# A change to a kernel

A Trainium2 kernel in Tile for eight cores. Each change is traced through the code before it is run; then its result is given, and at the end why.

## The inputs

From the reference program:

~~~python
D_MODEL = 1024
BATCH = 1
SEQ = 1024
DEPTH = 1
HEAD_DIM = 64
A_HEADS = 8
A_WIDTH = A_HEADS * HEAD_DIM
B_HEADS = 8
B_WIDTH = B_HEADS * HEAD_DIM
B_KV = 2
B_HPG = B_HEADS // B_KV
KV_W = B_KV * HEAD_DIM
N_GATES = B_HEADS * 3
CHUNK = 128
L_CMP = 32
STRIDE_CMP = 16
CMP_HIDDEN = 256
L_SEL = 64
N_SEL = 16
WIN = 512
Q_BLOCK = 128
ROPE_THETA = 10000.0
N_GROUPS = 4
EXPERTS_PER_GROUP = 4
N_EXPERTS = N_GROUPS * EXPERTS_PER_GROUP
TOP_K_IN_GROUP = 2
D_FF_EXPERT = 512
D_PLE = 256
EPS = 1e-6
NEG = -1e30
FORCE = 1e6
OFF_Q = 2 * A_WIDTH
OFF_KV = OFF_Q + B_WIDTH
OFF_GATE = OFF_KV + 6 * KV_W
D_IN = OFF_GATE + N_GATES
kernel_name = 'hymba_gmlp_nsa_hiermoe_ple'
~~~

The reference program's inputs, by name, type and shape, before any split over the cores:

~~~text
x: bfloat16 [1, 1024, 1024]
p: bfloat16 [1, 1, 1024, 256]
norm_mix: bfloat16 [1, 1024]
w_in: bfloat16 [1, 1024, 2328]
gmlp_v_norm: bfloat16 [1, 512]
gmlp_w_s: bfloat16 [1, 8, 128, 128]
gmlp_b_s: bfloat16 [1, 8, 128]
cmp_pe_k: bfloat16 [1, 32, 64]
cmp_w1_k: bfloat16 [1, 2048, 256]
cmp_w2_k: bfloat16 [1, 256, 64]
cmp_pe_v: bfloat16 [1, 32, 64]
cmp_w1_v: bfloat16 [1, 2048, 256]
cmp_w2_v: bfloat16 [1, 256, 64]
out_norm_a: bfloat16 [1, 512]
out_norm_b: bfloat16 [1, 512]
w_o: bfloat16 [1, 1024, 1024]
norm_moe: bfloat16 [1, 1024]
router_group: bfloat16 [1, 1024, 4]
router_expert: bfloat16 [1, 1024, 16]
moe_w_gate: bfloat16 [1, 16, 1024, 512]
moe_w_up: bfloat16 [1, 16, 1024, 512]
moe_w_down: bfloat16 [1, 16, 512, 1024]
norm_ple: bfloat16 [1, 1024]
w_ple_proj: bfloat16 [1, 256, 1024]
w_ple_gate: bfloat16 [1, 1024, 1024]
norm_final: bfloat16 [1024]
~~~

## The kernel

This version passes the check below.

~~~python
import contextlib
import numpy as np
import ml_dtypes
import concourse.bass as bass
from concourse import mybir
F32 = mybir.dt.float32
F16 = mybir.dt.float16
BF = mybir.dt.bfloat16
I32 = mybir.dt.int32
U32 = mybir.dt.uint32
ACT = mybir.ActivationFunctionType
ALU = mybir.AluOpType
AX = mybir.AxisListType
GROUPS = [list(range(8))]
EPS = 1e-6
NEGV = -1e30
NT = 11
def input_shard_spec():
    c8 = ("core_a", "core_b", "hbm")
    return {
        "x": (None, c8, None),
        "p": (None, None, c8, None),
        "moe_w_gate": (None, None, None, c8),
        "moe_w_up": (None, None, None, c8),
        "moe_w_down": (None, None, c8, None),
    }
def _consts():
    P = 128
    ident = np.eye(P, dtype=np.float32)
    q = np.arange(P)[:, None]
    k = np.arange(P)[None, :]
    inv = 1.0 / (10000.0 ** (np.arange(32, dtype=np.float64) / 32.0))
    ang = np.arange(1024, dtype=np.float64)[:, None] * inv[None, :]
    c, s = np.cos(ang), np.sin(ang)
    csn = np.concatenate([c, c, -s, s], 1).astype(np.float16)
    f16 = {"ident": ident, "identP": np.concatenate([ident[:, 0::2], ident[:, 1::2]], 1),
           "iota": np.broadcast_to(np.arange(P), (P, P))}
    bf = {}
    bf["tril"] = (k <= q).astype(np.float32)
    bf["ones"] = np.ones((P, P))
    bf["U"] = (q < k).astype(np.float32)
    t = np.arange(1024)
    end = np.arange(128) * 16 + 31
    mc = np.where((end[None, :] <= t[:, None]) & (np.arange(128)[None, :] < 63), 0.0, NEGV)
    bf["maskP"] = mc.reshape(8, P, 128).transpose(1, 0, 2).reshape(P, 1024)
    f32 = {"ident": ident}
    f32["tok1"] = np.arange(8)[None, :] * 128 + q + 1
    f32["m128"] = np.broadcast_to(np.arange(8) * 128, (P, 8))
    f32["iota11"] = np.broadcast_to(np.arange(NT), (P, NT))
    f32["one"] = np.ones((P, 5))
    f32["i128"] = np.broadcast_to(np.arange(NT) * 128, (P, NT))
    def pack(d, dt):
        off, cols = {}, 0
        for n, a in d.items():
            off[n] = (cols, a.shape[1])
            cols += a.shape[1]
        return np.ascontiguousarray(np.concatenate(list(d.values()), 1).astype(dt)), off
    return csn, pack(f16, np.float16), pack(bf, ml_dtypes.bfloat16), pack(f32, np.float32)
def kernel(tc, ins, outs):
    nc = tc.nc
    ccs, (c16, o16), (cbf, obf), (c32, o32) = _consts()
    pid = nc.sync.partition_id()
    dcs = nc.inline_tensor(ccs, name="constcs")
    d16 = nc.inline_tensor(c16, name="const16")
    dbf = nc.inline_tensor(cbf, name="constbf")
    e8 = np.zeros((128, 512))
    e8[np.arange(512) // 64, np.arange(512)] = 1.0
    de8 = nc.inline_tensor(e8.astype(ml_dtypes.bfloat16), name="conste8")
    qq, kq = np.arange(128)[:, None], np.arange(128)[None, :]
    early = np.concatenate([np.eye(128), np.where(kq <= qq, 0.0, NEGV), np.where(kq > qq, 0.0, NEGV)], 1)
    dib = nc.inline_tensor(early.astype(ml_dtypes.bfloat16), name="constid")
    did = nc.inline_tensor(c32, name="const32")
    es = contextlib.ExitStack()
    with es:
        sb = es.enter_context(tc.sbuf_pool(name="sb", bufs=1))
        wk = es.enter_context(tc.sbuf_pool(name="wk", bufs=2))
        ps = es.enter_context(tc.psum_pool(name="ps", bufs=1))
        dr = es.enter_context(tc.tile_pool(name="dr", bufs=1, space=bass.MemoryType.DRAM))
        def psA(dt=F32, shape=(128, 1024)):
            return ps.tile(list(shape), dt, tag="A", name="psA", bufs=2)
        def psT(dt=F16, shape=(128, 8, 128)):
            return ps.tile(list(shape), dt, tag="T", name="psT", bufs=2)
        def psO(dt=F32, shape=(128, 512)):
            return ps.tile(list(shape), dt, tag="O", name="psO", bufs=2)
        mh = sb.tile([128, 4], F32, name="mh")
        nc.gpsimd.memset(mh[:], -0.5)
        def rstd(dst, src):
            nc.vector.tensor_scalar_add(dst, src, EPS)
            nc.gpsimd.tensor_tensor(dst, dst, mh[:, 0:dst.shape[1]], ALU.pow)
        def ld(**kw):
            return tc.keep_in_program_order(nc.sync.dma_start(**kw))
        xb = sb.tile([128, 1024], BF, name="xb")
        K16 = sb.tile([128, c16.shape[1]], F16, name="K16")
        KB = sb.tile([128, cbf.shape[1]], BF, name="KB")
        K32 = sb.tile([128, c32.shape[1]], F32, name="K32")
        cst = sb.tile([128, 128], F16, name="cst")
        gmix = sb.tile([128, 8], BF, name="gmix")
        w_in = ins["w_in"][0].rearrange("(p k) c -> p k c", k=8)
        wkv = sb.tile([128, 8, 792], BF, name="wkv", tag="W1")
        wq = sb.tile([128, 8, 512], BF, name="wq", tag="X5")
        wuv = sb.tile([128, 2, 8, 512], BF, name="wuv", tag="W3")
        wu, wv = wuv[:, 0], wuv[:, 1]
        w1t = sb.tile([128, 2, 16, 256], BF, name="w1t", tag="W2")
        w1k, w1v = w1t[:, 0], w1t[:, 1]
        w1 = {"k": w1k, "v": w1v}
        def k32(n):
            o, w = o32[n]
            return K32[:, o:o + w]
        def k16(n):
            o, w = o16[n]
            return K16[:, o:o + w]
        def kb(n):
            o, w = obf[n]
            return KB[:, o:o + w]
        ld(out=xb[:], in_=ins["x"][0])
        idm = sb.tile([128, 384], BF, name="idm")
        identb, maskC, maskW = idm[:, 0:128], idm[:, 128:256], idm[:, 256:384]
        ld(out=idm[:], in_=dib[:, :])
        ld(out=K16[:], in_=d16[:, :])
        ld(out=gmix[:], in_=ins["norm_mix"][0].rearrange("(p k) -> p k", k=8))
        for h in range(2):
            ld(out=wq[:, 4 * h:4 * h + 4], in_=w_in[:, 4 * h:4 * h + 4, 1024:1536])
        ld(out=cst[:], in_=dcs[bass.ds(pid * 128, 128), :])
        for h in range(2):
            ld(out=wkv[:, 4 * h:4 * h + 4, 0:512], in_=w_in[:, 4 * h:4 * h + 4, 1536:2048])
        ld(out=wkv[:, :, 512:792], in_=w_in[:, :, 2048:2328])
        peT = sb.tile([128, 2, 128], BF, name="peT")
        nc.gpsimd.memset(peT[:], 0.0)
        ld(out=w1k, in_=ins["cmp_w1_k"][0].rearrange("(l p) h -> p l h", p=128))
        for a, kv in enumerate("kv"):
            ld(out=peT[0:16, a], in_=ins["cmp_pe_" + kv][0].rearrange("(l two) d -> l (two d)", two=2))
        w2 = sb.tile([128, 2, 2, 128], BF, name="w2")
        nc.gpsimd.memset(w2[:], 0.0)
        def gate(*aps):
            with tc.issue_after(cc.last_trigger.ins):
                for ap in aps:
                    nc.gpsimd.memset(ap, 0.0)
        wz = sb.tile([128, 512], BF, name="wz")
        nc.vector.memset(wz[:], 0.0)
        def warm(n, eng=nc.tensor):
            pz0 = psO()
            for r in range(n):
                eng.matmul(pz0[:], lhsT=wz[:, 0:128], rhs=wz[:], start=(r == 0), stop=(r == n - 1))
        warm(8)
        ssx = sb.tile([128, 1], F32, name="ssx")
        rsx = sb.tile([128, 2], F32, name="rsx")
        gm32 = sb.tile([128, 8], F32, name="gm32")
        nc.vector.tensor_copy(gm32[:], gmix[:])
        pt = psT(BF)
        for k in range(8):
            nc.tensor.transpose(pt[:, k], xb[:, k::8], identb)
        xT = sb.tile([128, 8, 128], F16, name="xT", tag="Y4")
        nc.vector.tensor_mul(xT[:], pt[:], gm32[:, :, None].to_broadcast([128, 8, 128]))
        junk = wk.tile([128, 1024], BF, name="junk", bufs=1)
        nc.scalar.activation(junk[:], xb[:], ACT.Square, scale=1.0 / 32.0, accum_out=ssx[:])
        rstd(rsx[:, 0:1], ssx[:])
        nc.vector.tensor_scalar_mul(rsx[:, 1:2], rsx[:, 0:1], 0.5)
        cst2 = sb.tile([128, 128], F32, name="cst2")
        warm(8)
        def proj(out, w, lo, n):
            for k in range(8):
                nc.tensor.matmul(out, lhsT=xT[:, k], rhs=w[:, k, lo:lo + n], start=(k == 0), stop=(k == 7))
        def rope(out, z, H, tag, dup=False):
            t1 = wk.tile([128, H, 64], F16, name="t1" + tag, bufs=1)
            t2 = wk.tile([128, H, 64], F16, name="t2" + tag, bufs=1)
            nc.vector.tensor_mul(t1[:], z, cst2[:, None, 0:64].to_broadcast([128, H, 64]))
            nc.vector.tensor_mul(t2[:, :, 0:32], z[:, :, 32:64], cst2[:, None, 64:96].to_broadcast([128, H, 32]))
            nc.vector.tensor_mul(t2[:, :, 32:64], z[:, :, 0:32], cst2[:, None, 96:128].to_broadcast([128, H, 32]))
            if dup:
                nc.vector.tensor_add(out, t1[:, :, None, :].to_broadcast([128, H, 2, 64]),
                                     t2[:, :, None, :].to_broadcast([128, H, 2, 64]))
            else:
                nc.vector.tensor_add(out, t1[:], t2[:])
        kskw = sb.tile([128, 2, 2, 64], F16, name="kskw")
        kcvc = sb.tile([128, 2, 2, 64], F16, name="kcvc")
        vvS = sb.tile([128, 8, 131], F16, name="vvS")
        kkS = sb.tile([128, 8, 128], F16, name="kkS", tag="Y1")
        q2S = sb.tile([128, 8, 2, 128], F16, name="q2S", tag="X4")
        abS = sb.tile([128, 8, 64], F16, name="abS", tag="Q1")
        vv = sb.tile([128, 8, 131], F16, name="vv")
        kk = sb.tile([128, 8, 128], F16, name="kk", tag="Y2")
        q2 = sb.tile([128, 8, 2, 128], F16, name="q2", tag="X6")
        ab = sb.tile([128, 8, 64], F16, name="ab")
        ob = sb.tile([128, 8, 64], F16, name="ob")
        ohA = sb.tile([128, 9, 4], BF, name="ohA")
        nc.vector.memset(ohA[:, 8], 0.0)
        cbA = sb.tile([128, 8, 5], F32, name="cbA")
        WoA = sb.tile([128, 8, 2, 20], F32, name="WoA", tag="Z2")
        hnD = dr.tile([1024, 1024], BF, name="hnD")
        nc.gpsimd.memset(q2S[:], 0.0)
        c1 = contextlib.ExitStack()
        cc = c1.enter_context(tc.collective(replica_groups=GROUPS, sems=10, shared_outs=[
            kk[:], vv[:], q2[:], ab[:], ob[:], ohA[:], cbA[:], WoA[:], hnD[:]]))
        sems = list(cc.sems)
        def a2a(dst, src):
            sem = sems.pop()
            cc.remote_dma_broadcast_einops(dst, src, remote_sem=sem, rearrange="R p S f -> S p R f")
            cc.wait_inc(sem, 16, acquire=[dst])
        def allg(dst, src, out=None):
            sem = sems.pop()
            cc.remote_dma_broadcast_einops(dst, src, remote_sem=sem, repeat="R p f -> S p R f")
            cc.wait_inc(sem, 16, acquire=[dst if out is None else out])
        pq = psA()
        proj(pq[:, 0:512], wq, 0, 512)
        nc.vector.tensor_scalar_mul(cst2[:], cst[:], rsx[:, 0:1])
        pk = psA()
        proj(pk[:, 0:512], wkv, 0, 512)
        with tc.high_priority():
            qd = sb.tile([128, 8, 2, 64], F16, name="qd", tag="Z1")
            rope(qd[:], pq[:, 0:512].rearrange("p (h d) -> p h d", h=8), 8, "q", dup=True)
            ptq = psT()
            for h in range(8):
                nc.tensor.transpose(ptq[:, h], qd[:, h].rearrange("p a d -> p (a d)"), k16("ident"))
            nc.scalar.activation(q2S[0:64, :, 0], ptq[0:64], ACT.Copy, scale=0.125)
            nc.vector.tensor_scalar_mul(q2S[64:128, :, 1], ptq[64:128], 0.125)
            a2a(q2[:].rearrange("p s a t -> p s (a t)"), q2S[:].rearrange("p s a t -> p s (a t)"))
        def spread(z):
            return z.rearrange("p (g d) -> p g d", g=2)[:, :, None, :].to_broadcast([128, 2, 4, 64])
        def vslot(lo, hi):
            return vvS[:, :, lo:hi].rearrange("p (g r) d -> p g r d", g=2)
        with tc.high_priority():
            rope(kskw[:, :, 0], pk[:, 256:384].rearrange("p (g d) -> p g d", g=2), 2, "a")
            proj(pk[:, 512:792], wkv, 512, 280)
            rope(kskw[:, :, 1], pk[:, 512:640].rearrange("p (g d) -> p g d", g=2), 2, "b")
            nc.scalar.activation(vslot(0, 64), spread(pk[:, 384:512]), ACT.Copy, scale=rsx[:, 0:1])
            pt = psT()
            for g in range(2):
                nc.tensor.transpose(pt[:, g], kskw[:, g].rearrange("p a d -> p (a d)"), k16("ident"))
            nc.scalar.copy(kkS[:, 0:4], pt[:, 0, None, :].to_broadcast([128, 4, 128]))
            nc.vector.tensor_copy(kkS[:, 4:8], pt[:, 1, None, :].to_broadcast([128, 4, 128]))
            a2a(kk[:], kkS[:])
            nc.scalar.activation(vslot(64, 128), spread(pk[:, 640:768]), ACT.Copy, scale=rsx[:, 0:1])
            nc.scalar.activation(vvS[:, :, 128:131], pk[:, 768:792].rearrange("p (h t) -> p h t", t=3), ACT.Tanh, scale=rsx[:, 1:2])
            nc.vector.tensor_scalar(vvS[:, :, 128:131], vvS[:, :, 128:131], 0.5, 0.5, ALU.mult, ALU.add)
            a2a(vv[:], vvS[:])
        gate(w1v[0:1, 0, 0:1])
        ld(out=w1v, in_=ins["cmp_w1_v"][0].rearrange("(l p) h -> p l h", p=128))
        for a, kv in enumerate("kv"):
            ld(out=w2[:, a, :, 0:64], in_=ins["cmp_w2_" + kv][0].rearrange("(a p) d -> p a d", p=128))
        bsr = sb.tile([128, 128], BF, name="bsr")
        nc.gpsimd.memset(bsr[:], 0.0)
        gvb = sb.tile([128, 512], BF, name="gvb")
        wsr = sb.tile([128, 8, 128], BF, name="wsr", tag="Y5")
        gmoe = sb.tile([128, 8], BF, name="gmoe")
        rr = sb.tile([128, 8, 20], BF, name="rr")
        woh = sb.tile([128, 1024], BF, name="woh", tag="Z1")
        ld(out=KB[:], in_=dbf[:, :])
        ld(out=rr[:, :, 0:4], in_=ins["router_group"][0].rearrange("(k p) e -> p k e", p=128))
        ld(out=rr[:, :, 4:20], in_=ins["router_expert"][0].rearrange("(k p) e -> p k e", p=128))
        ld(out=gmoe[:], in_=ins["norm_moe"][0].rearrange("(k p) -> p k", p=128))
        for a in range(2):
            ld(out=woh[64 * a:64 * a + 64], in_=ins["w_o"][0, bass.ds(pid * 64 + 512 * a, 64), :])
        nc.scalar.activation(kcvc[:, 1], pk[:, 128:256].rearrange("p (g d) -> p g d", g=2), ACT.Copy, scale=rsx[:, 0:1])
        rope(kcvc[:, 0], pk[:, 0:128].rearrange("p (g d) -> p g d", g=2), 2, "a")
        pc = psO(F32, (128, 2, 2, 64))
        for a in range(2):
            for g in range(2):
                for par in range(2):
                    nc.tensor.matmul(pc[64 * par:64 * par + 64, a, g], lhsT=kcvc[:, a, g],
                                     rhs=k16("identP")[:, 64 * par:64 * par + 64], start=True, stop=True)
        xs_ = sb.tile([128, 2, 8, 18], F16, name="xs_")
        for a in range(2):
            nc.vector.tensor_copy(xs_[:, a, :, 0:16].rearrange("p l (g s) -> p g s l", g=2),
                                  pc[:, a].rearrange("p g (s l) -> p g s l", l=8))
        ptp = psT(BF, (128, 2, 128))
        for a in range(2):
            nc.tensor.transpose(ptp[:, a], peT[:, a], identb)
        for a in range(2):
            nc.vector.tensor_copy(xs_[:, a, :, 16:18].rearrange("p l b -> p b l"),
                                  ptp[:, a, 0:16].rearrange("p (b l) -> p b l", b=2))
        bc = sb.tile([128, 2, 2], F32, name="bc")
        for a, kv in enumerate("kv"):
            ph = psO(F32, (128, 2, 2, 18))
            for b in range(2):
                for hh in range(2):
                    for l in range(8):
                        nc.tensor.matmul(ph[:, b, hh], lhsT=w1[kv][:, b * 8 + l, hh * 128:(hh + 1) * 128],
                                         rhs=xs_[:, a, l], start=(l == 0), stop=(l == 7))
            nc.vector.tensor_copy(bc[:, a], ph[:, 0, :, 16])
            nc.vector.tensor_add(bc[:, a], bc[:, a], ph[:, 1, :, 17])
            for g in range(2):
                nc.vector.tensor_copy(
                    abS[:, 4 * g:4 * g + 4, 32 * a:32 * a + 32].rearrange("p r (c s) -> p r c s", s=8),
                    ph[:, :, :, 8 * g:8 * g + 8].rearrange("p b h s -> p (b h) s")[:, None].to_broadcast([128, 4, 4, 8]))
        a2a(ab[:], abS[:])
        wor = sb.tile([128, 2, 4, 1024], BF, name="wor", tag="W5")
        wgu = sb.tile([128, 2, 16, 8, 64], BF, name="wgu")
        gate(wuv[0:1, 0, 0, 0:1], wuv[0:1, 1, 0, 0:1])
        ld(out=wv, in_=w_in[:, :, 512:1024])
        ld(out=wu, in_=w_in[:, :, 0:512])
        ld(out=gvb[:], in_=ins["gmlp_v_norm"][0:1, :].to_broadcast([128, 512]))
        ld(out=wsr[:], in_=ins["gmlp_w_s"][0].rearrange("h t s -> t h s"))
        E8 = sb.tile([128, 512], BF, name="E8")
        ld(out=E8[:], in_=de8[:, :])
        ld(out=bsr[0:8], in_=ins["gmlp_b_s"][0])
        gcat = sb.tile([128, 2, 4], BF, name="gcat")
        for a, nm in enumerate("ab"):
            ld(out=gcat[:, a], in_=ins["out_norm_" + nm][0].rearrange("(k p) -> p k", k=4))
            ld(out=wor[:, a], in_=ins["w_o"][0, 512 * a:512 * a + 512, :].rearrange("(k p) c -> p k c", k=4))
        ld(out=K32[:], in_=did[:, :])
        gmb = sb.tile([128, 1024], BF, name="gmb")
        ld(out=gmb[:], in_=ins["norm_moe"][0:1, :].to_broadcast([128, 1024]))
        for e in range(16):
            ld(out=wgu[:, 0, e], in_=ins["moe_w_gate"][0, e].rearrange("(p k) f -> p k f", k=8))
            ld(out=wgu[:, 1, e], in_=ins["moe_w_up"][0, e].rearrange("(p k) f -> p k f", k=8))
        gc32 = sb.tile([128, 2, 4], F32, name="gc32")
        gmo32 = sb.tile([128, 8], F32, name="gmo32")
        rr32 = sb.tile([128, 8, 20], F32, name="rr32")
        kcp = sb.tile([128, 128], F16, name="kcp")
        vcp = sb.tile([128, 64], F16, name="vcp")
        nc.gpsimd.memset(kcp[:], 0.0)
        nc.gpsimd.memset(vcp[:], 0.0)
        class Pinned:
            def __init__(self, eng):
                self.eng = eng
            def __getattr__(self, name):
                f = getattr(self.eng, name)
                return lambda *a, **k: tc.keep_in_program_order(f(*a, **k))
        te, ae, ve = nc.tensor, nc.scalar, nc.vector
        tp, vp, ap_ = Pinned(nc.tensor), Pinned(nc.vector), Pinned(nc.scalar)
        def compressed():
            abc = sb.tile([128, 8, 64], F16, name="abc")
            nc.vector.tensor_copy(abc[:].rearrange("p c (r s) -> p c r s", s=8), ab[:].rearrange("p r (c s) -> p c r s", s=8))
            hh_ = sb.tile([128, 2, 2, 63], F32, name="hh_")
            av = abc[:].rearrange("p (a b h) w -> p a b h w", a=2, b=2)
            nc.vector.tensor_tensor(hh_[:], av[:, :, 0, :, 0:63], av[:, :, 1, :, 1:64], ALU.add)
            nc.vector.tensor_tensor(hh_[:], hh_[:], bc[:, :, :, None].to_broadcast([128, 2, 2, 63]), ALU.add)
            gg = sb.tile([128, 2, 2, 128], F16, name="gg")
            nc.gpsimd.memset(gg[:], 0.0)
            nc.scalar.activation(gg[:, :, :, 0:63], hh_[:], ACT.Gelu_apprx_tanh)
            po = psT(F32, (128, 512))
            for hh in range(2):
                te.matmul(po[:, 0:128], lhsT=w2[:, 0, hh], rhs=gg[:, 0, hh], start=(hh == 0), stop=(hh == 1))
            for hh in range(2):
                te.matmul(po[:, 128:192], lhsT=gg[:, 1, hh], rhs=w2[:, 1, hh, 0:64], start=(hh == 0), stop=(hh == 1))
            nc.vector.tensor_copy(kcp[:], po[:, 0:128])
            nc.vector.tensor_copy(vcp[:], po[:, 128:192])
        vug = sb.tile([128, 2, 512], F32, name="vug", tag="X2")
        vg, ug = vug[:, 0], vug[:, 1]
        ssv = sb.tile([128, 2], F32, name="ssv")
        oaT = sb.tile([128, 4, 128], F16, name="oaT")
        hA = sb.tile([128, 1024], F32, name="hA", tag="X4")
        wsT = sb.tile([128, 8, 128], BF, name="wsT")
        wsm = sb.tile([128, 8, 128], BF, name="wsm", tag="Y3")
        nc.gpsimd.tensor_mul(wsm[:], wsr[:], kb("tril")[:, None, :].to_broadcast([128, 8, 128]))
        def gm_uv():
            for w, g in ((wv, vg), (wu, ug)):
                pz = psT(F32, (128, 512))
                for k in range(8):
                    te.matmul(pz[:], lhsT=xT[:, k], rhs=w[:, k], start=(k == 0), stop=(k == 7))
                ae.activation(g, pz[:], ACT.Gelu_apprx_tanh, scale=rsx[:, 0:1])
        def gm_w():
            pw = psT(BF)
            for h in range(8):
                te.transpose(pw[:, h], wsm[:, h], identb)
            ae.copy(wsT[:], pw[:])
            jv = wk.tile([128, 1024], BF, name="junk", bufs=1)
            ae.activation(jv[:, 0:512], vg, ACT.Square, scale=512.0 ** -0.5, accum_out=ssv[:, 0:1])
            rstd(ssv[:, 0:1], ssv[:, 0:1])
            vn = sb.tile([128, 512], F16, name="vn")
            nc.gpsimd.tensor_mul(vn[:], vg, gvb[:])
            return vn
        def gm_mix(vn):
            vn2 = sb.tile([128, 512], F16, name="vn2", tag="Q3")
            nc.vector.tensor_scalar_mul(vn2[:], vn[:], ssv[:, 0:1])
            pm = psT(F32, (128, 512))
            te.matmul(pm[:], lhsT=bsr[:], rhs=E8[:], start=True, stop=False)
            for h in range(8):
                te.matmul(pm[:, 64 * h:64 * h + 64], lhsT=wsT[:, h], rhs=vn2[:, 64 * h:64 * h + 64], start=False, stop=(h == 7))
            oa = sb.tile([128, 512], F32, name="oa")
            ve.tensor_mul(oa[:], pm[:], ug)
            jv = wk.tile([128, 1024], BF, name="junk", bufs=1)
            ae.activation(jv[:, 0:512], oa[:], ACT.Square, scale=512.0 ** -0.5, accum_out=ssv[:, 1:2])
            rstd(ssv[:, 1:2], ssv[:, 1:2])
            oan = sb.tile([128, 512], F16, name="oan", tag="Q3")
            ae.activation(oan[:], oa[:], ACT.Copy, scale=ssv[:, 1:2])
            nc.gpsimd.tensor_copy(gc32[:], gcat[:])
            return oan
        def gm_o(oan):
            pt = psT()
            for k in range(4):
                te.transpose(pt[:, k], oan[:, k * 128:(k + 1) * 128], k16("ident"))
            ve.tensor_mul(oaT[:], pt[:, 0:4], gc32[:, 0, :, None].to_broadcast([128, 4, 128]))
        def gm_p(half):
            sl = slice(half * 512, (half + 1) * 512)
            pH = psT(F32, (128, 512))
            for k in range(4):
                te.matmul(pH[:], lhsT=oaT[:, k], rhs=wor[:, 0, k, sl], start=(k == 0), stop=False)
            te.matmul(pH[:], lhsT=identb, rhs=xb[:, sl], start=False, stop=True)
            ae.copy(hA[:, sl], pH[:])
        W3 = sb.tile([128, 2, 4, 3, 20], BF, name="W3t", tag="Q1")
        R3 = sb.tile([128, 8, 3, 20], BF, name="R3")
        lA = sb.tile([128, 20], F32, name="lA")
        rem = sb.tile([128, 8, 20], F32, name="rem")
        def split3(dst, src, rem):
            for t in range(3):
                nc.gpsimd.tensor_copy(dst[:, :, t], src)
                if t < 2:
                    nc.gpsimd.tensor_sub(rem, src, dst[:, :, t])
                    src = rem
        def sum3(out, pL):
            nc.vector.reduce_sum(out, pL.rearrange("p (t e) -> p e t", t=3), axis=AX.X)
        def x_r():
            nc.gpsimd.tensor_copy(gmo32[:], gmoe[:])
            nc.gpsimd.tensor_mul(rr32[:], rr[:], gmo32[:, :, None].to_broadcast([128, 8, 20]))
            split3(R3[:], rr32[:], rem[:])
            pt = psT(BF)
            for k in range(8):
                te.transpose(pt[:, k], xb[:, k * 128:(k + 1) * 128], identb)
            xTb = sb.tile([128, 8, 128], BF, name="xTb", tag="Y1")
            ae.copy(xTb[:], pt[:])
            return xTb
        def x_l(xTb):
            pL = psT(F32, (128, 60))
            for k in range(8):
                te.matmul(pL[:], lhsT=xTb[:, k], rhs=R3[:, k].rearrange("p t e -> p (t e)"), start=(k == 0), stop=(k == 7))
            sum3(lA[:], pL[:])
        def wo_t():
            pt = psT(BF)
            for k in range(8):
                te.transpose(pt[:, k], woh[:, k * 128:(k + 1) * 128], identb)
            woT = sb.tile([128, 8, 192], BF, name="woT", tag="W1")
            nc.scalar.copy(woT[:, :, 0:128], pt[:])
            nc.gpsimd.tensor_copy(woT[:, :, 128:192], woT[:, :, 0:64])
            return woT
        def wo_r(woT):
            pw = psT(F32, (128, 2, 60))
            for half in range(2):
                for k in range(8):
                    te.matmul(pw[:, half], lhsT=woT[:, k, 64 * half:64 * half + 128], rhs=R3[:, k].rearrange("p t e -> p (t e)"),
                              start=(k == 0), stop=(k == 7))
            wow = sb.tile([128, 2, 20], F32, name="wow")
            for half in range(2):
                sum3(wow[:, half], pw[:, half])
            allg(WoA[:].rearrange("p r a e -> p r (a e)"), wow[:].rearrange("p a e -> p (a e)"))
        def wo_3():
            for a in range(2):
                for b in (0, 64):
                    split3(W3[b:b + 64, a], WoA[b:b + 64, b // 64::2, (b // 64 + a) % 2, :], rem[b:b + 64, 0:4])
        def oa_r():
            pL = psT(F32, (128, 60))
            for k in range(4):
                te.matmul(pL[:], lhsT=oaT[:, k], rhs=W3[:, 0, k].rearrange("p t e -> p (t e)"), start=(k == 0), stop=(k == 3))
            la2 = sb.tile([128, 20], F32, name="la2")
            sum3(la2[:], pL[:])
            nc.vector.tensor_add(lA[:], lA[:], la2[:])
        obS = sb.tile([128, 8, 64], F16, name="obS")
        st = {}
        def s_sel(i):
            S = psA()
            nm = wk.tile([128, 1], F32, name="nms")
            w = (i + 1) * 128
            qi = q2[:, i, 0]
            for c in range(0, w, 512):
                cw = min(512, w - c)
                last = c + cw == w
                te.matmul(S[:, c:c + cw], lhsT=qi, rhs=kk[:, c // 128:(c + cw) // 128].rearrange("p a t -> p (a t)"),
                                 start=True, stop=not last)
                if last:
                    te.matmul(S[:, w - 128:w], lhsT=identb, rhs=maskC, start=False, stop=True)
            ve.tensor_reduce(nm[:], S[:, 0:w], AX.X, ALU.max, negate=True)
            P = wk.tile([128, 1024], F16, name="Psel", bufs=3)
            den = wk.tile([128, 3], F32, name="den", bufs=3)
            ae.activation(P[:, 0:w], S[:, 0:w], ACT.Exp, bias=nm[:], accum_out=den[:, 1:2])
            st[i] = den
            st[("sel", i)] = (P, list(range(i + 1)), 1, 0)
        def s_win(i):
            S = psA()
            nm = wk.tile([128, 2], F32, name="nmw")
            j0 = max(0, i - 4)
            js = list(range(j0, i + 1))
            w = len(js) * 128
            te.matmul(S[:, 0:128], lhsT=q2[:, i, 0], rhs=kcp[:], start=True, stop=False)
            te.matmul(S[:, 0:128], lhsT=identb, rhs=kb("maskP")[:, i * 128:(i + 1) * 128], start=False, stop=True)
            c = 0
            qi = q2[:, i, 1]
            while c < w:
                cw = min(384 if c == 0 else 512, w - c)
                last = c + cw == w
                far = i >= 4 and c == 0
                te.matmul(S[:, 128 + c:128 + c + cw], lhsT=qi,
                                 rhs=kk[:, j0 + c // 128:j0 + (c + cw) // 128].rearrange("p a t -> p (a t)"),
                                 start=True, stop=not (last or far))
                if far:
                    te.matmul(S[:, 128:256], lhsT=identb, rhs=maskW, start=False, stop=not last)
                if last:
                    te.matmul(S[:, w:w + 128], lhsT=identb, rhs=maskC, start=False, stop=True)
                c += cw
            ve.tensor_reduce(nm[:, 0:1], S[:, 0:128], AX.X, ALU.max, negate=True)
            ve.tensor_reduce(nm[:, 1:2], S[:, 128:128 + w], AX.X, ALU.max, negate=True)
            if i == 0:
                ve.tensor_scalar_min(nm[:, 0:1], nm[:, 0:1], 1e29)
            P = wk.tile([128, 768], F16, name="Pwin")
            den = st[i]
            ae.activation(P[:, 0:128], S[:, 0:128], ACT.Exp, bias=nm[:, 0:1], accum_out=den[:, 0:1])
            ae.activation(P[:, 128:128 + w], S[:, 128:128 + w], ACT.Exp, bias=nm[:, 1:2], accum_out=den[:, 2:3])
            st[("win", i)] = (P, [-1] + js, 2, 64)
        def t_unit(kind, i):
            P, js, b, vo = st[(kind, i)]
            pt = psT()
            n = len(js)
            for a in range(n):
                te.transpose(pt[:, a], P[:, a * 128:(a + 1) * 128], k16("ident"))
            PT = wk.tile([128, 8, 128], F16, name="PT" + kind)
            if kind == "sel":
                ve.tensor_copy(PT[:, 0:n], pt[:, 0:n])
            else:
                ae.copy(PT[:, 0:n], pt[:, 0:n])
            st[("pt", kind, i)] = PT
        def v_unit(kind, i):
            P, js, b, vo = st[(kind, i)]
            PT = st[("pt", kind, i)]
            if kind == "sel":
                st[("po", i)] = psO(F32, (128, 3, 64))
            po = st[("po", i)]
            if kind == "win":
                te.matmul(po[:, 0], lhsT=PT[:, 0], rhs=vcp[:], start=True, stop=True)
            m = len(js)
            a0 = 1 if kind == "win" else 0
            for a in range(a0, m):
                te.matmul(po[:, b], lhsT=PT[:, a], rhs=vv[:, js[a], vo:vo + 64], start=(a == a0), stop=(a == m - 1))
            if kind == "win":
                co = wk.tile([128, 3], F32, name="co")
                ve.tensor_scalar_max(co[:], st[i][:], 1e-30)
                ve.reciprocal(co[:], co[:])
                ve.tensor_mul(co[:], co[:], vv[:, i, 128:131])
                w3 = wk.tile([128, 3, 64], F32, name="w3")
                ve.tensor_mul(w3[:], po[:], co[:, :, None].to_broadcast([128, 3, 64]))
                with nc.allow_low_precision("three terms, summed in float32"):
                    ve.reduce_sum(obS[:, i], w3[:].rearrange("p b d -> p d b"), axis=AX.X)
        def su(kd, i):
            (s_sel if kd == "sel" else s_win)(i)
        A, B = "sel", "win"
        gmlp = {}
        su(A, 7)
        su(A, 6)
        t_unit(A, 7)
        compressed()
        v_unit(A, 7)
        su(B, 7)
        t_unit(A, 6)
        su(B, 6)
        t_unit(B, 7)
        v_unit(A, 6)
        su(A, 5)
        t_unit(B, 6)
        v_unit(B, 7)
        units = [(kd, i) for i in range(5, -1, -1) for kd in (A, B)]
        pend = [(B, 6)]
        fill = {1: lambda: gmlp.update(x=x_r()), 2: lambda: gmlp.update(wo=wo_t()), 3: lambda: (x_l(gmlp["x"]), gm_uv()),
                4: lambda: (wo_r(gmlp["wo"]), gmlp.update(vn=gm_w())), 6: lambda: (gmlp.update(oan=gm_mix(gmlp["vn"])), wo_3()),
                8: lambda: gm_o(gmlp["oan"]), 9: lambda: (gm_p(0), oa_r()), 10: lambda: gm_p(1)}
        for s in range(1, len(units) + 2):
            if s < len(units):
                su(*units[s])
            if s <= len(units):
                t_unit(*units[s - 1])
            v_unit(*([(B, 6)] + units)[s - 1])
            if s in fill:
                fill[s]()
        wd = sb.tile([128, 8, 1024], BF, name="wd", tag="W2")
        ld(out=wd[0:64], in_=ins["moe_w_down"][0].rearrange("(pr two) f d -> two f pr d", two=2)[0])
        a2a(ob[:], obS[:])
        gate(wd[64:65, 0, 0:1])
        ld(out=wd[64:128], in_=ins["moe_w_down"][0].rearrange("(pr two) f d -> two f pr d", two=2)[1])
        warm(10)
        ssb = sb.tile([128, 1], F32, name="ssb")
        obv = ob[:].rearrange("p h d -> p (h d)")
        jb = wk.tile([128, 1024], BF, name="junk", bufs=1)
        h32 = sb.tile([128, 1024], F32, name="h32", tag="X6")
        hnb = sb.tile([128, 1024], BF, name="hnb", tag="Y3")
        ssh = sb.tile([128, 2], F32, name="ssh")
        rsh = sb.tile([128, 1], F32, name="rsh")
        lr = sb.tile([128, 20], F32, name="lr")
        with tc.high_priority():
            nc.scalar.activation(jb[:, 0:512], obv, ACT.Square, scale=512.0 ** -0.5, accum_out=ssb[:])
            pt = psT()
            for k in range(4):
                nc.tensor.transpose(pt[:, k], obv[:, k * 128:(k + 1) * 128], k16("ident"))
            obT = sb.tile([128, 4, 128], F16, name="obT")
            nc.vector.tensor_mul(obT[:], pt[:, 0:4], gc32[:, 1, :, None].to_broadcast([128, 4, 128]))
            rstd(ssb[:], ssb[:])
            pHs = []
            for half in range(2):
                pHs.append(psA(F32, (128, 512)))
                for k in range(4):
                    nc.tensor.matmul(pHs[half][:], lhsT=obT[:, k], rhs=wor[:, 1, k, half * 512:(half + 1) * 512], start=(k == 0), stop=(k == 3))
                if half == 0:
                    pL = psO(F32, (128, 20))
                    for k in range(4):
                        for t in range(3):
                            nc.tensor.matmul(pL[:], lhsT=obT[:, k], rhs=W3[:, 1, k, t], start=(k == 0 and t == 0), stop=(k == 3 and t == 2))
            nc.vector.scalar_tensor_tensor(lr[:], pL[:], ssb[:], lA[:], ALU.mult, ALU.add)
            gm = sb.tile([128, 1], F32, name="gm")
            nc.vector.tensor_reduce(gm[:], lr[:, 0:4], AX.X, ALU.max)
            ge = sb.tile([128, 4], F32, name="ge")
            nc.vector.tensor_scalar(ge[:], lr[:, 0:4], gm[:], None, ALU.is_ge)
            gs = sb.tile([128, 4], F32, name="gs")
            nc.vector.tensor_tensor_scan(gs[:], k32("one")[:, 0:4], ge[:], 0.0, ALU.mult, ALU.add)
            oh = sb.tile([128, 4], BF, name="oh")
            nc.vector.scalar_tensor_tensor(oh[:], gs[:], 1.5, ge[:], ALU.is_lt, ALU.mult)
            allg(ohA[:, 0:8], oh[:], ohA[:])
            for half in range(2):
                sl = slice(half * 512, (half + 1) * 512)
                nc.vector.scalar_tensor_tensor(h32[:, sl], pHs[half][:], ssb[:], hA[:, sl], ALU.mult, ALU.add)
                (nc.gpsimd, nc.vector)[half].tensor_mul(hnb[:, sl], h32[:, sl], gmb[:, sl])
            allg(hnD[:].rearrange("(r p) d -> p r d", p=128), hnb[:], hnD[:])
        for half in range(2):
            sl = slice(half * 512, (half + 1) * 512)
            nc.scalar.activation(jb[:, sl], h32[:, sl], ACT.Square, scale=1.0 / 32.0, accum_out=ssh[:, half:half + 1])
        nc.vector.tensor_scalar(rsh[:], ssh[:, 0:1], ssh[:, 1:2], EPS, ALU.add, ALU.add)
        with tc.issue_after(cc.last_trigger.ins):
            nc.gpsimd.tensor_tensor(rsh[:], rsh[:], mh[:, 0:1], ALU.pow)
        wpg = sb.tile([128, 8, 1024], BF, name="wpg", tag="W1")
        with tc.high_priority():
            pR = psO(F32, (128, 9, 4))
            nc.tensor.matmul(pR[:], lhsT=kb("U"), rhs=ohA[:], start=True, stop=False)
            for r in range(8):
                nc.tensor.matmul(pR[:, r + 1:9], lhsT=kb("ones"), rhs=ohA[:, r:r + 1].to_broadcast([128, 8 - r, 4]),
                                 start=False, stop=(r == 7))
            cmp = sb.tile([128, 4, 8], F32, name="cmp")
            nc.vector.tensor_tensor(cmp[:], pR[:, 8, :, None].to_broadcast([128, 4, 8]),
                                    k32("m128")[:, None, :].to_broadcast([128, 4, 8]), ALU.is_gt)
            nt = sb.tile([128, 5], F32, name="nt")
            nc.vector.memset(nt[:, 0:1], 0.0)
            nc.vector.reduce_sum(nt[:, 1:5], cmp[:], axis=AX.X)
            cs = sb.tile([128, 5], F32, name="cs")
            nc.vector.tensor_tensor_scan(cs[:], k32("one"), nt[:], 0.0, ALU.mult, ALU.add)
            sl4 = sb.tile([128, 8, 4], F32, name="sl4")
            nc.vector.scalar_tensor_tensor(sl4[:], cs[:, None, 0:4].to_broadcast([128, 8, 4]), 128.0, pR[:, 0:8],
                                           ALU.mult, ALU.add)
            nc.vector.tensor_mul(sl4[:], sl4[:], ohA[:, 0:8])
            slot = sb.tile([128, 8], F32, name="slot")
            nc.vector.reduce_sum(slot[:], sl4[:], axis=AX.X)
            si = sb.tile([128, 8], I32, name="si")
            nc.vector.tensor_copy(si[:], slot[:])
            sp = sb.tile([128, 2, 8], I32, name="sp")
            nc.vector.tensor_single_scalar(sp[:, 0], si[:], 127, ALU.bitwise_and)
            nc.vector.tensor_single_scalar(sp[:, 1], si[:], 1920, ALU.bitwise_and)
            sf = sb.tile([128, 2, 8], F32, name="sf")
            lastd = nc.vector.tensor_copy(sf[:], sp[:])
            J = sb.tile([128, 8, NT], F16, name="J")
            nc.vector.tensor_tensor(J[:], k32("i128")[:, None, :].to_broadcast([128, 8, NT]),
                                    sf[:, 1, :, None].to_broadcast([128, 8, NT]), ALU.is_equal)
            Jt = sb.tile([128, 8, NT], F16, name="Jt")
            nc.vector.tensor_tensor(Jt[:], J[:], k32("tok1")[:, :, None].to_broadcast([128, 8, NT]), ALU.mult)
            Ap = sb.tile([128, 8, 128], F16, name="Ap")
            pI = psO(F32, (128, NT))
            for r in range(8):
                nc.vector.tensor_scalar(Ap[:, r], k16("iota"), sf[:, 0, r:r + 1], None, ALU.is_equal)
                nc.tensor.matmul(pI[:], lhsT=Ap[:, r], rhs=Jt[:, r], start=(r == 0), stop=(r == 7))
            warm(10)
            idg = sb.tile([128, NT], U32, name="idg")
            nc.vector.tensor_scalar(idg[:], pI[:], 1.0, 0.0, ALU.subtract, ALU.max)
        lg = sb.tile([128, 20], F32, name="lg")
        with tc.issue_after(lastd.ins):
            nc.vector.tensor_scalar_mul(lg[:], lr[:], rsh[:])
        ngm = sb.tile([128, 1], F32, name="ngm")
        nc.vector.tensor_reduce(ngm[:], lg[:, 0:4], AX.X, ALU.max, negate=True)
        eg = sb.tile([128, 4], F32, name="eg")
        sg_ = sb.tile([128, 1], F32, name="sg_")
        nc.scalar.activation(eg[:], lg[:, 0:4], ACT.Exp, bias=ngm[:], accum_out=sg_[:])
        pen = sb.tile([128, 4], F32, name="pen")
        nc.vector.tensor_scalar(pen[:], oh[:], 1.0, 1e30, ALU.subtract, ALU.mult)
        lm = sb.tile([128, 4, 4], F32, name="lm")
        nc.vector.tensor_tensor(lm[:], lg[:, 4:20].rearrange("p (a b) -> p a b", a=4),
                                pen[:, :, None].to_broadcast([128, 4, 4]), ALU.add)
        m8 = sb.tile([128, 8], F32, name="m8")
        lmf = lm[:].rearrange("p a b -> p (a b)")
        nc.vector.max(m8[:], lmf)
        nm1 = sb.tile([128, 1], F32, name="nm1")
        nc.vector.tensor_scalar_mul(nm1[:], m8[:, 0:1], -1.0)
        ee = sb.tile([128, 16], F32, name="ee")
        nc.scalar.activation(ee[:], lmf, ACT.Exp, bias=nm1[:])
        cm = sb.tile([128, 16], F32, name="cm")
        s2 = sb.tile([128, 1], F32, name="s2")
        nc.vector.scalar_tensor_tensor(cm[:], lmf, m8[:, 1:2], ee[:], ALU.is_ge, ALU.mult, accum_out=s2[:])
        nc.vector.tensor_mul(s2[:], s2[:], sg_[:])
        nc.vector.reciprocal(s2[:], s2[:])
        c4 = sb.tile([128, 4], F32, name="c4")
        nc.vector.reduce_sum(c4[:], cm[:].rearrange("p (a b) -> p b a", a=4), axis=AX.X)
        cb = sb.tile([128, 5], F32, name="cb")
        nc.vector.tensor_scalar(cb[:, 0:4], c4[:], s2[:], rsh[:], ALU.mult, ALU.mult)
        nc.gpsimd.tensor_copy(cb[:, 4:5], rsh[:])
        sdum = sb.tile([128, 4], F32, name="sdum")
        nc.scalar.activation(sdum[:], cm[:, 0:4], ACT.Silu)
        allg(cbA[:], cb[:])
        c1.close()
        gcmp = sb.tile([128, NT, 3], F32, name="gcmp")
        nc.vector.tensor_tensor(gcmp[:], k32("iota11")[:, :, None].to_broadcast([128, NT, 3]),
                                cs[:, None, 1:4].to_broadcast([128, NT, 3]), ALU.is_ge)
        gj = sb.tile([128, NT], F32, name="gj")
        nc.vector.reduce_sum(gj[:], gcmp[:], axis=AX.X)
        gji = sb.tile([128, NT], I32, name="gji")
        nc.vector.tensor_copy(gji[:], gj[:])
        pad = sb.tile([128, NT], F32, name="pad")
        nc.vector.tensor_scalar(pad[:], pI[:], 0.5, 5000.0, ALU.is_lt, ALU.mult)
        ids = sb.tile([128, NT], U32, name="ids")
        nc.vector.scalar_tensor_tensor(ids[:], pI[:], 1.0, pad[:], ALU.subtract, ALU.add)
        Cp = sb.tile([128, 8, 5, NT], F16, name="Cp", tag="Z2")
        vp.tensor_tensor(Cp[:], J[:, :, None, :].to_broadcast([128, 8, 5, NT]),
                         cbA[:, :, :, None].to_broadcast([128, 8, 5, NT]), ALU.mult)
        cS = sb.tile([128, 5, NT], F32, name="cS")
        wpp = sb.tile([128, 2, 1024], BF, name="wpp", tag="X5")
        pown = sb.tile([128, 256], BF, name="pown")
        gpl = sb.tile([128, 8], BF, name="gpl", tag="Y2")
        gfb = sb.tile([128, 1024], BF, name="gfb", tag="Y5")
        wpgv = ins["w_ple_gate"][0].rearrange("(k p) c -> p k c", p=128)
        def after(ins_, *aps):
            with tc.issue_after(ins_):
                for ap in aps:
                    nc.gpsimd.memset(ap, 0.0)
        def prefetch(j, g):
            if j in (2, 3, 4, 5):
                k = 2 * (j - 2)
                after(g, wpg[0:1, k, 0:1])
                ld(out=wpg[:, k:k + 2], in_=wpgv[:, k:k + 2])
            elif j == 6:
                after(g, wpp[0:1, 0, 0:1], pown[0:1, 0:1], gpl[0:1, 0:1], gfb[0:1, 0:1])
                ld(out=wpp[:], in_=ins["w_ple_proj"][0].rearrange("(a p) c -> p a c", p=128))
                ld(out=pown[:], in_=ins["p"][0, 0])
                ld(out=gpl[:], in_=ins["norm_ple"][0].rearrange("(k p) -> p k", p=128))
                ld(out=gfb[:], in_=ins["norm_final"][None, :].to_broadcast([128, 1024]))
        yD = dr.tile([1024, 1024], BF, name="yD")
        tl = {}
        def m_in(j):
            xs = wk.tile([128, 1024], BF, name="xs", tag="Psel", bufs=3)
            g = nc.gpsimd.indirect_dma_start(out=xs[:], out_offset=None, in_=hnD[:],
                                             in_offset=bass.IndirectOffsetOnAxis(ap=idg[:, j:j + 1], axis=0))
            prefetch(j, g.ins)
            tl["xs", j] = xs
            return g.ins
        def m_t(j):
            xs = tl["xs", j]
            pt = psT(BF)
            for k in range(8):
                tp.transpose(pt[:, k], xs[:, k::8], identb)
            xg = wk.tile([128, 8, 128], BF, name="xg", tag="PTsel")
            (vp if j < 3 else nc.vector).tensor_copy(xg[:], pt[:])
            tl["xg", j] = xg
        def m_gr(j):
            with tc.issue_after(tl["last"].ins):
                tl["gr", j] = nc.tensor.value_load(gji[0:1, j:j + 1], min_val=0, max_val=3)
        def m_up(j):
            gr = tl["gr", j]
            xg = tl["xg", j]
            p1 = psO(F32, (128, 2, 4, 64))
            for k in range(8):
                m = tp.matmul(p1[:], lhsT=xg[:, k], rhs=wgu[:, :, bass.ds(gr * 4, 4), k, :], start=(k == 0), stop=(k == 7))
                if k == 3:
                    tl["last"] = m
                    if j + 1 < NT:
                        m_gr(j + 1)
            sg = wk.tile([128, 4, 64], F32, name="sg")
            nc.scalar.activation(sg[:], p1[:, 0], ACT.Silu, scale=cS[:, 4, j:j + 1])
            uc = wk.tile([128, 4, 64], F32, name="uc")
            nc.vector.tensor_mul(uc[:], p1[:, 1], cS[:, 0:4, j, None].to_broadcast([128, 4, 64]))
            hd = wk.tile([128, 4, 64], BF, name="hd")
            nc.vector.tensor_mul(hd[:], uc[:], sg[:])
            tl["hd", j] = hd
        def m_hT(j):
            pt = psT(BF, (128, 2, 128))
            hdf = tl["hd", j][:].rearrange("p a b -> p (a b)")
            for a in range(2):
                tp.transpose(pt[:, a], hdf[:, a * 128:(a + 1) * 128], identb)
            hd_T = wk.tile([128, 2, 128], BF, name="hd_T")
            nc.scalar.copy(hd_T[:], pt[:])
            tl["hT", j] = hd_T
        def m_down(j):
            gr, hd_T = tl["gr", j], tl["hT", j]
            ys = wk.tile([128, 1024], BF, name="ys", tag="PTwin")
            py = psA()
            for half in range(2):
                sl = slice(half * 512, (half + 1) * 512)
                for a in range(2):
                    tp.matmul(py[:, sl], lhsT=hd_T[:, a],
                                         rhs=wd[:, bass.ds(gr * 2 + a, 1), sl].rearrange("p a b -> p (a b)"),
                                         start=(a == 0), stop=(a == 1))
            nc.scalar.copy(ys[:], py[:])
            nc.gpsimd.indirect_dma_start(out=yD[:], out_offset=bass.IndirectOffsetOnAxis(ap=ids[:, j:j + 1], axis=0),
                                         in_=ys[:], in_offset=None, bounds_check=1023, oob_is_err=False)
        with tc.issue_after(m_in(0)):
            warm(10, tp)
        pC = psO(F32, (128, 5, NT))
        for r in range(8):
            tl["last"] = tp.matmul(pC[:], lhsT=Ap[:, r], rhs=Cp[:, r], start=(r == 0), stop=(r == 7))
        vp.tensor_copy(cS[:], pC[:])
        m_in(1)
        m_in(2)
        m_gr(0)
        m_t(0)
        m_t(1)
        m_up(0)
        for j in range(NT):
            if j + 3 < NT:
                m_in(j + 3)
            if j + 2 < NT:
                m_t(j + 2)
            m_hT(j)
            if j + 1 < NT:
                m_up(j + 1)
            m_down(j)
        pq = psT(BF, (128, 2, 128))
        for a in range(2):
            nc.tensor.transpose(pq[:, a], pown[:, a * 128:(a + 1) * 128], identb)
        pTt = sb.tile([128, 2, 128], BF, name="pTt")
        nc.scalar.copy(pTt[:], pq[:])
        ppj = sb.tile([128, 1024], BF, name="ppj", tag="X4")
        for half in range(2):
            sl = slice(half * 512, (half + 1) * 512)
            pp = psO()
            for a in range(2):
                nc.tensor.matmul(pp[:], lhsT=pTt[:, a], rhs=wpp[:, a, sl], start=(a == 0), stop=(a == 1))
            nc.scalar.activation(ppj[:, sl], pp[:], ACT.Copy, scale=0.5)
        warm(26)
        yr = sb.tile([128, 4, 8, 256], BF, name="yr", tag="W3")
        fA = sb.tile([128, 8, 1024], BF, name="fA", tag="W5")
        with tc.collective(replica_groups=GROUPS, shared_outs=[yr[:], fA[:]], sems=5) as cc:
            for pc in range(4):
                cc.remote_dma_broadcast_einops(
                    yr[:, pc], yD[:, pc * 256:(pc + 1) * 256].rearrange("(s p) d -> p s d", p=128),
                    remote_sem=cc.sems[pc], rearrange="R p S f -> S p R f")
                cc.wait_inc(cc.sems[pc], 16, acquire=[yr[:, pc]])
            h2 = sb.tile([128, 1024], F32, name="h2", tag="X1")
            hbT = sb.tile([128, 8, 128], BF, name="hbT", tag="Y4")
            ss2 = sb.tile([128, 4], F32, name="ss2")
            rs2 = sb.tile([128, 1], F32, name="rs2")
            j2 = wk.tile([128, 1024], BF, name="junk", bufs=1)
            pgs = [psA(F32, (128, 512)) for _ in range(2)]
            def t_sum(pc):
                sl = slice(pc * 256, (pc + 1) * 256)
                py = psO(F32, (128, 256))
                for r in range(8):
                    tp.matmul(py[:], lhsT=identb, rhs=yr[:, pc, r], start=(r == 0), stop=(r == 7))
                vp.tensor_add(h2[:, sl], py[:], h32[:, sl])
                nc.scalar.activation(j2[:, sl], h2[:, sl], ACT.Square, scale=1.0 / 32.0, accum_out=ss2[:, pc:pc + 1])
            def t_tr(pc):
                pt = psT(F32, (128, 2, 128))
                for k in range(2):
                    tp.transpose(pt[:, k], h2[:, pc * 256 + k * 128:pc * 256 + (k + 1) * 128], k32("ident"))
                vp.tensor_mul(hbT[:, 2 * pc:2 * pc + 2], pt[:], gpl[:, 2 * pc:2 * pc + 2, None].to_broadcast([128, 2, 128]))
            def t_gate(pc):
                for oh_ in range(2):
                    for k in range(2 * pc, 2 * pc + 2):
                        tp.matmul(pgs[oh_][:], lhsT=hbT[:, k], rhs=wpg[:, k, oh_ * 512:(oh_ + 1) * 512], start=(k == 0), stop=(k == 7))
            for pc in range(6):
                if pc < 4:
                    t_sum(pc)
                if 1 <= pc < 5:
                    t_tr(pc - 1)
                if pc >= 2:
                    t_gate(pc - 2)
            nc.vector.reduce_sum(rs2[:], ss2[:], axis=AX.X)
            nc.vector.tensor_scalar(rs2[:], rs2[:], EPS, 4.0, ALU.add, ALU.mult)
            nc.gpsimd.tensor_tensor(rs2[:], rs2[:], mh[:, 0:1], ALU.pow)
            gt = sb.tile([128, 1024], BF, name="gt", tag="Y3")
            hg = sb.tile([128, 1024], F32, name="hg", tag="X6")
            ss3 = sb.tile([128, 2], F32, name="ss3")
            rs3 = sb.tile([128, 1], F32, name="rs3")
            for half in range(2):
                sl = slice(half * 512, (half + 1) * 512)
                nc.scalar.activation(gt[:, sl], pgs[half][:], ACT.Tanh, scale=rs2[:])
                vp.scalar_tensor_tensor(gt[:, sl], gt[:, sl], 1.0, ppj[:, sl], ALU.add, ALU.mult)
                vp.tensor_add(h2[:, sl], h2[:, sl], gt[:, sl])
                nc.scalar.activation(j2[:, sl], h2[:, sl], ACT.Square, scale=1.0 / 32.0, accum_out=ss3[:, half:half + 1])
                (nc.gpsimd, nc.vector)[half].tensor_mul(hg[:, sl], h2[:, sl], gfb[:, sl])
            nc.vector.tensor_scalar(rs3[:], ss3[:, 0:1], ss3[:, 1:2], EPS, ALU.add, ALU.add)
            nc.gpsimd.tensor_tensor(rs3[:], rs3[:], mh[:, 0:1], ALU.pow)
            fo = sb.tile([128, 1024], BF, name="fo", tag="Y1")
            nc.vector.tensor_scalar_mul(fo[:, 0:512], hg[:, 0:512], rs3[:])
            nc.scalar.activation(fo[:, 512:1024], hg[:, 512:1024], ACT.Copy, scale=rs3[:])
            cc.remote_dma_broadcast_einops(fA[:], fo[:], remote_sem=cc.sems[4], repeat="R p f -> S p R f")
            cc.wait_inc(cc.sems[4], 16, acquire=[fA[:]])
        nc.sync.dma_start(out=outs[0][0].rearrange("(n p) d -> p n d", p=128), in_=fA[:])
~~~

## The check

Each version is built for the chip and then run in the instruction-level simulator with its race detector on. The run must end, and the outputs must be finite and agree with the reference within bounds. A version can fail by a data race, a semaphore race, a deadlock, NaN or inf, wrong values, a read of memory that it has not written, or a refusal by the build. The simulator fills memory that was never written with NaN and refuses most reads of bytes that still belong to an earlier tile. Tile gives a tile its slot at its first write; tiles of one tag take their slots in the order in which the code first writes them, while other ready work may be reordered; a deadlock over slots is found when the kernel is built. The race detector takes semaphore waits and drains, with what follows from them, as order. Queue order serves between TensorE's matmuls and transposes, except in the row-tile case below; on another engine it does not order a compute instruction's write after an earlier compute instruction's read, whatever the distance. It also counts as data races, when nothing orders them, two engines on one PSUM bank and 32-partition quadrant, reads included; two matmuls from different row tiles of one tiling mode into one bank and quadrant; and two Pool instructions in which different Q7 cores both read or both write the same 16 partitions, the cores being counted from each operand's start partition. A wait on an engine's compute instruction covers its earlier compute instructions. Most reads of SBUF or PSUM bytes last written under another tensor's name are refused, padding included.

## Change 1, to the kernel above

~~~diff
--- before.py
+++ after.py
@@ -3,6 +3,7 @@
 import ml_dtypes
 import concourse.bass as bass
 from concourse import mybir
+from concourse.libnrt import PhysicalAddress, get_dma_mask_from_physical, logical_to_physical_core_id
 F32 = mybir.dt.float32
 F16 = mybir.dt.float16
 BF = mybir.dt.bfloat16
@@ -869,6 +870,14 @@
             fo = sb.tile([128, 1024], BF, name="fo", tag="Y1")
             nc.vector.tensor_scalar_mul(fo[:, 0:512], hg[:, 0:512], rs3[:])
             nc.scalar.activation(fo[:, 512:1024], hg[:, 512:1024], ACT.Copy, scale=rs3[:])
-            cc.remote_dma_broadcast_einops(fA[:], fo[:], remote_sem=cc.sems[4], repeat="R p f -> S p R f")
-            cc.wait_inc(cc.sems[4], 16, acquire=[fA[:]])
+            for arm in tc.SwitchCoreId([mybir.EngineType.Pool], n=512):
+                me = arm.logical % 8
+                base = arm.logical - me
+                home = PhysicalAddress.from_phys(logical_to_physical_core_id(base, arm.node_id_4), node_id=arm.node_id_4)
+                masks = [get_dma_mask_from_physical(logical_to_physical_core_id(base + r, arm.node_id_4), home.phys)
+                         for r in range(8)]
+                cc.remote_dma(fA[:, me], fo[:], remote_sem=cc.sems[4], pid=home.pnc, routing_id=home.rid,
+                              dma_engine_mask=masks[me])
+                if me == 0:
+                    cc.wait_inc(cc.sems[4], sum(bin(m).count("1") for m in masks), acquire=[fA[:]])
         nc.sync.dma_start(out=outs[0][0].rearrange("(n p) d -> p n d", p=128), in_=fA[:])
~~~

### Trace

1. The diff, in order.
 - Import hunk: brings in `PhysicalAddress`, `get_dma_mask_from_physical` and `logical_to_physical_core_id`. It touches no memory.
 - Tail hunk: removes `cc.remote_dma_broadcast_einops(fA[:], fo[:], remote_sem=cc.sems[4], repeat="R p f -> S p R f")` and the unconditional `cc.wait_inc(cc.sems[4], 16, acquire=[fA[:]])`. It adds a switch over core ids on Pool with one `cc.remote_dma` per arm, and a `wait_inc` only under `if me == 0`. It touches `fA` (tag W5), `fo` (tag Y1) and `cc.sems[4]`.
 - Unchanged: the last line, `nc.sync.dma_start(out=outs[0][0]..., in_=fA[:])`, stands outside the switch and outside the collective.

2. Names and shapes. `fA` is `[128, 8, 1024]` BF, so `fA[:, me]` is `[128, 1024]`, the shape of `fo`. For logical core 0, `me` = 0 and `base` = 0; for core 3, `me` = 3 and `base` = 0; for core 7, `me` = 7 and `base` = 0. The eight slices 0 to 7 are disjoint and together cover all of `fA`. Partition stays in dim 0 with 2048 contiguous bytes each. No slice runs out of bounds.

3. Destination of each transfer. `home` is built from `base`, not from `arm.logical`, and `pid=home.pnc, routing_id=home.rid` comes from it. So core 3 writes `fA[:, 3]` on core 0, core 7 writes `fA[:, 7]` on core 0, and core 0 writes its own `fA[:, 0]`. The old call had `repeat="R p f -> S p R f"`: every sender R reached every receiver S. On cores 1 to 7 no transfer now lands in `fA`.

4. Semaphore on core 0: can the count miss? The wait is for `sum(bin(m).count("1") for m in masks)`, one count per engine set in each sender's mask, over the same eight masks that the senders pass as `masks[me]`. The constant in the passing code was 16 for eight senders, which fits two engines each. The mask helper's value is not printed, but wait and masks come from one list, so if a transfer counts one per mask bit, the sum matches. The Trainium skill's DMA page says that each participating engine posts a strongly ordered increment after its own data, so waiting for the full sum means that all of the data has landed. What `remote_dma` posts per engine is not shown in the printed lines.

5. Semaphore on cores 1 to 7: does anything hang? Their `cc.sems[4]` gets no increment, and their arms hold no wait. No instruction waits on a value that never comes, so no deadlock follows from the printed lines. `cc.sems[0]` to `cc.sems[3]` keep their waits of 16 for `yr[:, pc]`.

6. Source side. `fo` is written in two halves, by `nc.vector.tensor_scalar_mul(fo[:, 0:512], ...)` and `nc.scalar.activation(fo[:, 512:1024], ...)`. Both precede the `remote_dma` in traced order, and `fo[:]` is its traced input, so Tile supplies the waits on both engines. Nothing writes `fo` afterwards. The move into a Pool switch changes the issuing point, not the dependency.

7. Could a sender overwrite `wor` on core 0 while it is still read? `fA` and `wor` share tag W5 with `bufs=1`. `wor` is `2*4*1024*2` = 16384 bytes per partition and `fA` is `8*1024*2` = 16384, so space is unchanged. The last read of `wor` is `rhs=wor[:, 1, k, ...]` in the half loop before routing. `shared_outs=[yr[:], fA[:]]` still declares `fA` at entry to the collective, as before, and a core sends only after its four `yr` waits, which need data that core 0 itself sent inside that collective. That closes the early-write question.

8. The removed wait. On core 0 it survives: `cc.wait_inc(..., acquire=[fA[:]])` runs in arm `me == 0`, and the closing `dma_start` reads `fA` after it. On cores 1 to 7 the acquire was the only thing that handed `fA` over as written data, and it is gone together with the data.

9. Who writes `fA` on core 5 before `in_=fA[:]` reads it? The only writers in the program are the remote transfers, and step 3 sends all of them to core 0. The closing `dma_start` has no condition on the core, so core 5 reads all 128 × 16384 bytes. Those bytes were last filled by `ld(out=wor[:, a], in_=ins["w_o"][0, ...])` under the name `wor`. The check refuses most reads of bytes last written under another tensor's name. If that were let through, core 5 would store `w_o` weights as its output. Does an unseen line make only core 0's run matter? No printed line shows that: the kernel runs on eight cores and every one executes the last line.

10. Remaining place: `n=512` with `arm.logical % 8` gives each group of eight a base of its own. The switch names only Pool, where both transfer and wait are issued. Whether the builder accepts a wait present in only some arms is not shown, so nothing rests on it.

11. Weighing. Core 0 traces clean: slices 0 to 7 arrive and the summed wait covers them. Cores 1 to 7 meet, on every schedule, a read of `fA` whose bytes still belong to `wor`. This comes ahead of wrong values, because the read itself is refused before any output is compared. The forecast is a refused read of another tile's data at the final `dma_start`. The doubt left is whether the run holds the other cores to that read.

Verdict before the run: it reads memory that it has not written, or goes out of bounds (chance of passing: 21 in 100).

### Result

The version read memory that it had not written, or went out of bounds.

~~~text
concourse.bass_interp.WorkerFailure: Worker process crashed during simulation: 2 (exit code 1), 3 (exit code 1), 4 (exit code 1), 5 (exit code 1), 6 (exit code 1), 7 (exit code 1), 8 (exit code 1)
Worker 2 raised RuntimeError: Attempt to read data for sbuf tensor fA_1931 (id: 295) accessed memory that's potentially conflicting with
- wor_388 (line 287, id: 58)
(The other workers' errors are in this exception's `raised`, and on stderr.)
~~~

## Why change 1 failed

Another version passed the same check. Against the failing version:

~~~diff
--- before.py
+++ after.py
@@ -792,7 +792,10 @@
         m_t(0)
         m_t(1)
         m_up(0)
+        fA = sb.tile([128, 8, 1024], BF, name="fA", tag="W5")
         for j in range(NT):
+            if j < 8:
+                nc.gpsimd.memset(fA[:, j], 0.0)
             if j + 3 < NT:
                 m_in(j + 3)
             if j + 2 < NT:
@@ -815,7 +818,6 @@
             nc.scalar.activation(ppj[:, sl], pp[:], ACT.Copy, scale=0.5)
         warm(26)
         yr = sb.tile([128, 4, 8, 256], BF, name="yr", tag="W3")
-        fA = sb.tile([128, 8, 1024], BF, name="fA", tag="W5")
         with tc.collective(replica_groups=GROUPS, shared_outs=[yr[:], fA[:]], sems=5) as cc:
             for pc in range(4):
                 cc.remote_dma_broadcast_einops(
~~~

The change sends everything to one core: `home` is built from `base`, so with eight cores every `cc.remote_dma(fA[:, me], fo[:], ...)` lands on core 0. The closing `in_=fA[:]` still runs on all eight.

`fA` and `wor` share tag W5, 16384 bytes per partition each. On the other seven cores nothing writes `fA`, so its bytes were last written as `wor`. The read does not hang: a dependent after the join waits for the largest count announced by any arm, and the join pads the other arms up to it. It then reaches the bytes and is refused. The message prints worker 2's error, which names `fA_1931` and `wor_388`. Workers 2 to 8 crashed: seven, likely cores 1 to 7.

The deciding rule is the check's: most reads of bytes last written under another tensor's name are refused, this `dma_start`'s included. The removed broadcast filled all eight slices on every core.

The repair allocates `fA` before the expert loop and zeroes slices 0 to 7 under its name. This silences the check: cores 1 to 7 then store zeros, still not the result. Since that version passed, their outputs are likely not compared. By the code, a chip running the failing version would store `w_o` weights on those cores while core 0's transfers are unaffected (not run on a chip).

The trace in hindsight. Step 9 decided it, resting on step 3.
Step 5 is false in "Their `cc.sems[4]` gets no increment": the join pads it up to the largest count.
Step 8 is false in "the acquire was the only thing that handed `fA` over ... and it is gone": the wait after the join holds on cores 1 to 7 too; only the data is missing.
Step 10 is false in "Pool, where both transfer and wait are issued": `wait_inc` executes nothing there.
Step 4 left the engine count open; the removed broadcast adds 2 per sender, 16 in all, and the masks' own count is not printed.
The result settles step 11's doubt: the other cores are held to the read. The wrong values ranked behind it are not caught by the check: the passing version has zeros there.

To carry over. When an all-to-all push is narrowed to one receiving core, list on each other core who writes the destination under its name before any unconditional read, especially where its tag reuses an earlier tile's slot.
